# Modulation dot products on the vector engine: ordering of the discarded product buffer, its placement in scratch, and the interleaving of modulation and weight-slab loads during the first FFN

A Trainium2 kernel in raw Bass, reviewed for correctness before it was run.

## The reference

~~~python
import jax
import jax.numpy as jnp
from jax import lax
import numpy as np
D_MODEL = 1024
BATCH = 1
SEQ = 512
DEPTH = 2
GRID_W = 64
CTX_LEN = 256
HEAD_DIM = 128
A_Q_HEADS = 4
A_KV_HEADS = 2
B_Q_HEADS = 4
B_KV_HEADS = 2
A_GROUP = A_Q_HEADS // A_KV_HEADS
B_GROUP = B_Q_HEADS // B_KV_HEADS
A_QW = A_Q_HEADS * HEAD_DIM
A_KVW = A_KV_HEADS * HEAD_DIM
B_QW = B_Q_HEADS * HEAD_DIM
B_KVW = B_KV_HEADS * HEAD_DIM
ATTN_SECTIONS = (A_QW, A_KVW, A_KVW, B_QW, B_KVW, B_KVW)
ATTN_IN = A_QW + 2 * A_KVW + B_QW + 2 * B_KVW
ATTN_MIX = A_QW + B_QW
ATTN_SCALE = HEAD_DIM ** -0.5
Q_BLOCK = 128
WINDOW = 128
ROPE_THETA = 10000.0
ROPE_AXIS_DIM = HEAD_DIM // 2
GLA_HEADS = 4
GLA_KEY_DIM = D_MODEL // 2
GLA_VAL_DIM = D_MODEL
GLA_DK = GLA_KEY_DIM // GLA_HEADS
GLA_DV = GLA_VAL_DIM // GLA_HEADS
GLA_IN = 2 * GLA_KEY_DIM + 2 * GLA_VAL_DIM
GLA_GATE_RANK = 16
GLA_GATE_NORM = 16.0
GLA_CHUNK = 64
D_FF = 2816
CONV_W = 3
N_ATTN_LAYERS = (DEPTH + 1) // 2
N_GLA_LAYERS = DEPTH // 2
DEEPNORM_ALPHA = (2 * DEPTH) ** 0.25
DEEPNORM_BETA = (8 * DEPTH) ** -0.25
EPS = 1e-6
kernel_name = 'hybrid_diffusion_trunk'
def layer_norm(x, g, b):
    xf = x.astype(jnp.float32)
    mu = jnp.mean(xf, axis=-1, keepdims=True)
    var = jnp.mean(jnp.square(xf - mu), axis=-1, keepdims=True)
    return ((xf - mu) * lax.rsqrt(var + EPS) * g + b).astype(x.dtype)
def rms_norm(x, g):
    xf = x.astype(jnp.float32)
    return (xf * lax.rsqrt(jnp.mean(jnp.square(xf), axis=-1, keepdims=True) + EPS) * g).astype(x.dtype)
def to_heads(z, n_heads, head_dim):
    b, t, _ = z.shape
    return z.reshape(b, t, n_heads, head_dim).transpose(0, 2, 1, 3)
def from_heads(z):
    b, h, t, d = z.shape
    return z.transpose(0, 2, 1, 3).reshape(b, t, h * d)
def merge_groups(o):
    b, hk, g, t, d = o.shape
    return from_heads(o.reshape(b, hk * g, t, d))
def axial_rope_tables(rows):
    row = jnp.repeat(jnp.arange(rows, dtype=jnp.float32), GRID_W)
    col = jnp.tile(jnp.arange(GRID_W, dtype=jnp.float32), rows)
    inv_freq = jnp.power(ROPE_THETA, -jnp.arange(ROPE_AXIS_DIM // 2, dtype=jnp.float32) * 2.0 / ROPE_AXIS_DIM)
    ang = jnp.concatenate([row[:, None] * inv_freq, col[:, None] * inv_freq], axis=-1)
    return jnp.cos(ang), jnp.sin(ang)
def apply_rope(z, cos, sin):
    zf = z.astype(jnp.float32)
    z1, z2 = zf[..., :HEAD_DIM // 2], zf[..., HEAD_DIM // 2:]
    return jnp.concatenate([z1 * cos - z2 * sin, z1 * sin + z2 * cos], axis=-1).astype(z.dtype)
def scores(q, k):
    return jnp.einsum('bhgqd,bhkd->bhgqk', q, k).astype(jnp.float32) * ATTN_SCALE
def ada_modulation(cond, w, b):
    return jnp.split(jax.nn.silu(cond) @ w + b, 6, axis=-1)
def attn_project(h, w_in, q_norm, k_norm, rope):
    p = h @ w_in
    parts, off = [], 0
    for width in ATTN_SECTIONS:
        parts.append(p[..., off:off + width])
        off += width
    aq, ak, av, bq, bk, bv = parts
    aq = rms_norm(to_heads(aq, A_Q_HEADS, HEAD_DIM), q_norm)
    ak = rms_norm(to_heads(ak, A_KV_HEADS, HEAD_DIM), k_norm)
    av = to_heads(av, A_KV_HEADS, HEAD_DIM)
    bq = to_heads(bq, B_Q_HEADS, HEAD_DIM)
    bk = to_heads(bk, B_KV_HEADS, HEAD_DIM)
    bv = to_heads(bv, B_KV_HEADS, HEAD_DIM)
    if rope is not None:
        cos, sin = rope
        aq, ak, bq, bk = [apply_rope(z, cos, sin) for z in (aq, ak, bq, bk)]
    b, _, t, _ = aq.shape
    aq = aq.reshape(b, A_KV_HEADS, A_GROUP, t, HEAD_DIM)
    bq = bq.reshape(b, B_KV_HEADS, B_GROUP, t, HEAD_DIM)
    return aq, ak, av, bq, bk, bv
def dense_attention(q, k, v):
    p = jax.nn.softmax(scores(q, k), axis=-1)
    return jnp.einsum('bhgqk,bhkd->bhgqd', p.astype(v.dtype), v)
def global_attention_latent(q, k_lat, v_lat, k_ctx, v_ctx):
    b, hk, g, n, d = q.shape
    nb = n // Q_BLOCK
    k_all = jnp.concatenate([k_lat, k_ctx], axis=2)
    v_all = jnp.concatenate([v_lat, v_ctx], axis=2)
    q_blocks = jnp.moveaxis(q.reshape(b, hk, g, nb, Q_BLOCK, d), 3, 0)
    o = lax.map(lambda qb: dense_attention(qb, k_all, v_all), q_blocks)
    return jnp.moveaxis(o, 0, 3).reshape(b, hk, g, n, d)
def window_attention_latent(q, k_lat, v_lat, k_ctx, v_ctx, sink):
    b, hk, g, n, d = q.shape
    nb = n // Q_BLOCK
    def bands(z):
        zp = jnp.pad(z, ((0, 0), (0, 0), (Q_BLOCK, Q_BLOCK), (0, 0))).reshape(b, hk, nb + 2, Q_BLOCK, d)
        return jnp.concatenate([zp[:, :, :-2], zp[:, :, 1:-1], zp[:, :, 2:]], axis=3)
    kb, vb = bands(k_lat), bands(v_lat)
    qb = q.reshape(b, hk, g, nb, Q_BLOCK, d)
    s_band = jnp.einsum('bhgnqd,bhnkd->bhgnqk', qb, kb).astype(jnp.float32) * ATTN_SCALE
    q_pos = jnp.arange(nb)[:, None, None] * Q_BLOCK + jnp.arange(Q_BLOCK)[None, :, None]
    k_pos = jnp.arange(nb)[:, None, None] * Q_BLOCK - Q_BLOCK + jnp.arange(3 * Q_BLOCK)[None, None, :]
    valid = (jnp.abs(k_pos - q_pos) <= WINDOW) & (k_pos >= 0) & (k_pos < n)
    s_band = jnp.where(valid, s_band, -jnp.inf)
    s_ctx = jnp.einsum('bhgnqd,bhcd->bhgnqc', qb, k_ctx).astype(jnp.float32) * ATTN_SCALE
    s_sink = jnp.broadcast_to(sink.astype(jnp.float32).reshape(1, hk, g, 1, 1, 1), s_ctx.shape[:-1] + (1,))
    p = jax.nn.softmax(jnp.concatenate([s_band, s_ctx, s_sink], axis=-1), axis=-1).astype(v_lat.dtype)
    n_band = 3 * Q_BLOCK
    n_ctx = k_ctx.shape[2]
    o = (jnp.einsum('bhgnqk,bhnkd->bhgnqd', p[..., :n_band], vb)
         + jnp.einsum('bhgnqc,bhcd->bhgnqd', p[..., n_band:n_band + n_ctx], v_ctx))
    return o.reshape(b, hk, g, n, d)
def sink_attention_context(q, k, v, sink):
    b, hk, g, t, d = q.shape
    s = scores(q, k)
    s_sink = jnp.broadcast_to(sink.astype(jnp.float32).reshape(1, hk, g, 1, 1), (b, hk, g, t, 1))
    p = jax.nn.softmax(jnp.concatenate([s, s_sink], axis=-1), axis=-1)[..., :-1]
    return jnp.einsum('bhgqk,bhkd->bhgqd', p.astype(v.dtype), v)
def attn_mixer(h_lat, h_ctx, w_in, q_norm, k_norm, sink, w_out, rope, need_ctx):
    aq, ak, av, bq, bk, bv = attn_project(h_lat, w_in, q_norm, k_norm, rope)
    caq, cak, cav, cbq, cbk, cbv = attn_project(h_ctx, w_in, q_norm, k_norm, None)
    o_a = global_attention_latent(aq, ak, av, cak, cav)
    o_b = window_attention_latent(bq, bk, bv, cbk, cbv, sink)
    y_lat = jnp.concatenate([merge_groups(o_a), merge_groups(o_b)], axis=-1) @ w_out
    y_ctx = None
    if need_ctx:
        co_a = dense_attention(caq, cak, cav)
        co_b = sink_attention_context(cbq, cbk, cbv, sink)
        y_ctx = jnp.concatenate([merge_groups(co_a), merge_groups(co_b)], axis=-1) @ w_out
    return y_lat, y_ctx
def gla_project(h, w_in, w_a1, w_a2, b_a):
    b, t, _ = h.shape
    p = h @ w_in
    q = p[..., :GLA_KEY_DIM]
    k = p[..., GLA_KEY_DIM:2 * GLA_KEY_DIM]
    v = p[..., 2 * GLA_KEY_DIM:2 * GLA_KEY_DIM + GLA_VAL_DIM]
    g = p[..., 2 * GLA_KEY_DIM + GLA_VAL_DIM:]
    q = to_heads(q, GLA_HEADS, GLA_DK) * (GLA_DK ** -0.5)
    k = to_heads(k, GLA_HEADS, GLA_DK)
    v = to_heads(v, GLA_HEADS, GLA_DV)
    low = jnp.einsum('btd,zdr->zbtr', h, w_a1)
    logits = jnp.einsum('zbtr,zrk->zbtk', low, w_a2) + b_a[:, None, None, :]
    log_decay = jax.nn.log_sigmoid(logits.astype(jnp.float32)) / GLA_GATE_NORM
    log_decay = log_decay.reshape(2, b, t, GLA_HEADS, GLA_DK).transpose(0, 1, 3, 2, 4)
    return q, k, v, g, log_decay
def gla_chunk_scan(q, k, v, log_decay, s0):
    b, h, t, dk = q.shape
    dv = v.shape[-1]
    nc = t // GLA_CHUNK
    def chunks(z):
        return jnp.moveaxis(z.astype(jnp.float32).reshape(b, h, nc, GLA_CHUNK, z.shape[-1]), 2, 0)
    lower = jnp.tril(jnp.ones((GLA_CHUNK, GLA_CHUNK), dtype=bool))[:, :, None]
    def step(state, inp):
        qc, kc, vc, lc = inp
        cum = jnp.cumsum(lc, axis=2)
        rel = jnp.where(lower, cum[:, :, :, None, :] - cum[:, :, None, :, :], -jnp.inf)
        attn = jnp.einsum('bhtd,bhsd,bhtsd->bhts', qc, kc, jnp.exp(rel))
        last = cum[:, :, -1:, :]
        out = attn @ vc + jnp.einsum('bhtd,bhdv->bhtv', qc * jnp.exp(cum), state)
        state = (jnp.exp(last[:, :, 0, :, None]) * state
                 + jnp.einsum('bhsd,bhsv->bhdv', kc * jnp.exp(last - cum), vc))
        return state, out
    s_fin, out = lax.scan(step, s0.astype(jnp.float32), (chunks(q), chunks(k), chunks(v), chunks(log_decay)))
    out = jnp.moveaxis(out, 0, 2).reshape(b, h, t, dv)
    return out.astype(v.dtype), s_fin
def gla_output(o, g, head_norm, w_out):
    o = from_heads(rms_norm(o, head_norm))
    return (o * jax.nn.silu(g)) @ w_out
def gla_mixer(h_lat, h_ctx, w_in, w_a1, w_a2, b_a, head_norm, w_out, need_ctx):
    flip = lambda z: jnp.flip(z, axis=2)
    q, k, v, g, ld = gla_project(h_lat, w_in, w_a1, w_a2, b_a)
    cq, ck, cv, cg, cld = gla_project(h_ctx, w_in, w_a1, w_a2, b_a)
    s0 = jnp.zeros((q.shape[0], GLA_HEADS, GLA_DK, GLA_DV), jnp.float32)
    co_f, cs_f = gla_chunk_scan(cq, ck, cv, cld[0], s0)
    co_b, cs_b = gla_chunk_scan(flip(cq), flip(ck), flip(cv), flip(cld[1]), s0)
    o_f, _ = gla_chunk_scan(q, k, v, ld[0], cs_f)
    o_b, _ = gla_chunk_scan(flip(q), flip(k), flip(v), flip(ld[1]), cs_b)
    y_lat = gla_output(o_f + flip(o_b), g, head_norm, w_out)
    y_ctx = None
    if need_ctx:
        y_ctx = gla_output(co_f + flip(co_b), cg, head_norm, w_out)
    return y_lat, y_ctx
def conv_ffn(h, w_up, conv_w, conv_b, w_down):
    t = h.shape[1]
    u = h @ w_up
    half = CONV_W // 2
    up = jnp.pad(u, ((0, 0), (half, half), (0, 0)))
    acc = conv_b + conv_w[0] * up[:, 0:t]
    for j in range(1, CONV_W):
        acc = acc + conv_w[j] * up[:, j:j + t]
    gate, val = jnp.split(acc, 2, axis=-1)
    return (jax.nn.silu(gate) * val) @ w_down
def setup_inputs(seed: int = 0) -> dict:
    key = jax.random.key(seed)
    ks = jax.random.split(key, 23)
    def nrm(k, shape, scale):
        return jax.random.normal(k, shape, jnp.float32) * scale
    d, f = D_MODEL, D_FF
    na, ng = N_ATTN_LAYERS, N_GLA_LAYERS
    return {
        'x': nrm(ks[0], (BATCH, SEQ, d), 1.0),
        'c': nrm(ks[1], (BATCH, d), 1.0),
        'ctx': nrm(ks[2], (BATCH, CTX_LEN, d), 1.0),
        'c_ctx': nrm(ks[3], (d,), 1.0),
        'ada_w': nrm(ks[4], (DEPTH, d, 6 * d), 0.5 * d ** -0.5),
        'ada_b': nrm(ks[5], (DEPTH, 6 * d), 0.01),
        'ln_g': 1.0 + nrm(ks[6], (DEPTH, 2, d), 0.02),
        'ln_b': nrm(ks[7], (DEPTH, 2, d), 0.02),
        'ffn_w_up': nrm(ks[8], (DEPTH, d, 2 * f), d ** -0.5),
        'ffn_conv_w': nrm(ks[9], (DEPTH, CONV_W, 2 * f), CONV_W ** -0.5),
        'ffn_conv_b': nrm(ks[10], (DEPTH, 2 * f), 0.01),
        'ffn_w_down': nrm(ks[11], (DEPTH, f, d), DEEPNORM_BETA * f ** -0.5),
        'attn_w_in': nrm(ks[12], (na, d, ATTN_IN), d ** -0.5),
        'attn_q_norm': 1.0 + nrm(ks[13], (na, HEAD_DIM), 0.02),
        'attn_k_norm': 1.0 + nrm(ks[14], (na, HEAD_DIM), 0.02),
        'attn_sink': nrm(ks[15], (na, B_Q_HEADS), 0.5),
        'attn_w_out': nrm(ks[16], (na, ATTN_MIX, d), DEEPNORM_BETA * ATTN_MIX ** -0.5),
        'gla_w_in': nrm(ks[17], (ng, d, GLA_IN), d ** -0.5),
        'gla_w_a1': nrm(ks[18], (ng, 2, d, GLA_GATE_RANK), d ** -0.5),
        'gla_w_a2': nrm(ks[19], (ng, 2, GLA_GATE_RANK, GLA_KEY_DIM), GLA_GATE_RANK ** -0.5),
        'gla_b_a': 1.0 + nrm(ks[20], (ng, 2, GLA_KEY_DIM), 0.5),
        'gla_head_norm': 1.0 + nrm(ks[21], (ng, GLA_DV), 0.02),
        'gla_w_out': nrm(ks[22], (ng, GLA_VAL_DIM, d), DEEPNORM_BETA * GLA_VAL_DIM ** -0.5),
    }
def reference(x, c, ctx, c_ctx, ada_w, ada_b, ln_g, ln_b, ffn_w_up, ffn_conv_w, ffn_conv_b, ffn_w_down,
              attn_w_in, attn_q_norm, attn_k_norm, attn_sink, attn_w_out,
              gla_w_in, gla_w_a1, gla_w_a2, gla_b_a, gla_head_norm, gla_w_out):
    rows = x.shape[1] // GRID_W
    rope = axial_rope_tables(rows)
    h, hc = x, ctx
    for i in range(DEPTH):
        need_ctx = i < DEPTH - 1
        sh1, sc1, g1, sh2, sc2, g2 = [m[:, None, :] for m in ada_modulation(c, ada_w[i], ada_b[i])]
        csh1, csc1, cg1, csh2, csc2, cg2 = ada_modulation(c_ctx, ada_w[i], ada_b[i])
        a_lat = h * (1 + sc1) + sh1
        a_ctx = hc * (1 + csc1) + csh1
        j = i // 2
        if i % 2 == 0:
            y, yc = attn_mixer(a_lat, a_ctx, attn_w_in[j], attn_q_norm[j], attn_k_norm[j], attn_sink[j],
                               attn_w_out[j], rope, need_ctx)
        else:
            y, yc = gla_mixer(a_lat, a_ctx, gla_w_in[j], gla_w_a1[j], gla_w_a2[j], gla_b_a[j],
                              gla_head_norm[j], gla_w_out[j], need_ctx)
        h = layer_norm(DEEPNORM_ALPHA * h + g1 * y, ln_g[i, 0], ln_b[i, 0])
        f = conv_ffn(h * (1 + sc2) + sh2, ffn_w_up[i], ffn_conv_w[i], ffn_conv_b[i], ffn_w_down[i])
        h = layer_norm(DEEPNORM_ALPHA * h + g2 * f, ln_g[i, 1], ln_b[i, 1])
        if need_ctx:
            hc = layer_norm(DEEPNORM_ALPHA * hc + cg1 * yc, ln_g[i, 0], ln_b[i, 0])
            fc = conv_ffn(hc * (1 + csc2) + csh2, ffn_w_up[i], ffn_conv_w[i], ffn_conv_b[i], ffn_w_down[i])
            hc = layer_norm(DEEPNORM_ALPHA * hc + cg2 * fc, ln_g[i, 1], ln_b[i, 1])
    return h
_drawn_inputs = setup_inputs
def setup_inputs(seed=0):
    import zlib
    import numpy as np
    out = dict(_drawn_inputs(seed))
    spreads = {}
    factors = {'ctx': 4.134,
     'c_ctx': 3.07,
     'ada_b': 8.0,
     'ffn_conv_b': 25.443,
     'attn_q_norm': 8.0,
     'attn_k_norm': 8.0,
     'attn_sink': 64.0,
     'gla_w_a1': 3.751,
     'gla_w_a2': 3.864,
     'gla_b_a': 3.005,
     'gla_head_norm': 46.752}
    for name, (base, spread) in spreads.items():
        noise = np.random.default_rng([zlib.crc32(name.encode()), seed]).standard_normal(out[name].shape)
        drawn = base * np.exp(spread * noise) if base else spread * noise
        out[name] = jnp.asarray(drawn.astype(out[name].dtype))
    for name, factor in factors.items():
        out[name] = (out[name] * factor).astype(out[name].dtype)
    return out
~~~

## The kernel before

This version failed with a data race:

~~~text
RaceCondition: Single-core race (core 0)
WRITE(junk_a_86) without proper synchronization with prior op WRITE(junk_a_86) which is DVE instruction #5, but this WRITE is only synchronized with DVE instructions through #0.
Prior Instruction I-9073 : DVE TENSOR_TENSOR_REDUCE wait:S[ada_first1]>=16 out=[dt.float32@junk_a_86_set:[[1024, 128], [1, 1024]], dt.float32@ada_raw_76_set:[[8, 128], [1, 1]]] in=[dt.float32@ada_w1_63_set:[[2048, 128], [1, 1024]], dt.float32@cond_rep_73_set:[[2048, 128], [1, 1024]], 0, 1] isa_opcode=174 verify=True op_name=TENSOR_TENSOR_REDUCE rd1_en=True subdim=0 shape=CustomDveShape.TTSS imm2=0.0 row=1 perf_max=0 stateful=False 
Current Instruction I-9075 : DVE TENSOR_TENSOR_REDUCE out=[dt.float32@junk_a_86_set:[[1024, 128], [1, 1024]], dt.float32@ada_raw_76_set+2:[[8, 128], [1, 1]]] in=[dt.float32@ada_w1_63_set+1024:[[2048, 128], [1, 1024]], dt.float32@cond_rep_73_set:[[2048, 128], [1, 1024]], 0, 1] isa_opcode=174 verify=True op_name=TENSOR_TENSOR_REDUCE rd1_en=True subdim=0 shape=CustomDveShape.TTSS imm2=0.0 row=1 perf_max=0 stateful=False 
~~~

Parts that the change does not touch are left out, as marked.

~~~python
from contextlib import ExitStack, nullcontext
import concourse.bass as bass
from concourse import mybir
FP32 = mybir.dt.float32
FP32R = mybir.dt.float32r
ALU = mybir.AluOpType
ACT = mybir.ActivationFunctionType
AX = mybir.AxisListType
P = 128
D_MODEL = 1024
KT = D_MODEL // P
LAT = 512
CTX = 256
TOK = LAT + CTX
GRID_W = 64
HEAD_DIM = 128
WINDOW = 128
N_HEADS = 4
N_KV = 2
D_FF = 2816
FT = D_FF // P
FF_GROUPS = (8, 8, 6)
CONV_W = 3
GLA_HEADS = 4
GLA_RANK = 16
GLA_CHUNK = 128
GLA_LEVELS = 7
ATTN_SCALE = HEAD_DIM ** -0.5
ALPHA = 4 ** 0.25
EPS = 1e-6
ROPE_THETA = 10000.0
MASKED = -1e30
ATTN_COLS = [0, 1, 2, 3, 4, 5, 8, 9, 10, 11, 12, 13, 6, 7, 14, 15]
HEAD_OF = {"aq": 0, "ak": 4, "bq": 6, "bk": 10, "av": 12, "bv": 14}
N_ATTN_IN = 16
S_ATTN_OUT = N_ATTN_IN
S_FFN0 = S_ATTN_OUT + KT
N_FFN = 2 * FT + KT * len(FF_GROUPS)
S_GLA = S_FFN0 + N_FFN
N_GLA_ALL = 1 + 4 + 8
N_GLA_LAT = 4 + 8
S_GLA_OUT = S_GLA + N_GLA_ALL + N_GLA_LAT
S_FFN1 = S_GLA_OUT + KT
S_LAST_UP = S_FFN0 + 2 * (FF_GROUPS[0] + FF_GROUPS[1]) + 2 * KT
N_SLABS = S_FFN1 + N_FFN
ADA_TILES = 48
SH1, SC1, G1, SH2, SC2, G2 = range(0, ADA_TILES, KT)
FIRST_PAIRS = [(first + 2 * m) // 2 for m in range(KT // 2) for first in (SH1, SC1)]
VEC_WIDTHS = [("cond", 2 * KT), ("ada_b", 2 * ADA_TILES), ("ln_g", 4 * KT), ("ln_b", 4 * KT),
              ("conv_w", 2 * CONV_W * 2 * FT), ("conv_b", 2 * 2 * FT), ("q_norm", 1), ("k_norm", 1),
              ("sink", N_HEADS), ("b_a", 2 * GLA_HEADS), ("head_norm", 2), ("eps", 1)]
VEC = {}
# ... lines 53 to 56 left out
N_VEC = _at
class Order:
    def __init__(self, engine, sem):
        self.engine, self.sem, self.n, self.extra = engine, sem, 0, 0
    def mark(self, instruction):
        instruction.then_inc(self.sem, 1)
        self.n += 1
        return self.n + self.extra
    def wait(self, value=None):
        self.engine.wait_ge(self.sem, self.n + self.extra if value is None else value)
    def enter(self, i, per):
        self.extra, self.start, self.per = i * per, self.n, per
    def leave(self, count):
        assert self.n - self.start == self.per, (self.n - self.start, self.per)
        self.n, self.extra = self.start + self.per * count, 0
def trunk(nc, x_in, vec_in, rep_in, slabs_in, first_in, ada_in, rope_in, band_in, eye_in, a2_in, level_in, out):
    ctx = ExitStack()
    with ctx:
# ... lines 75 to 98 left out
        vec = place("vec", [N_VEC])
        mods = place("mods", [2, ADA_TILES, 2])
        cond = place("cond", [KT, 2])
        cond_rep_at = top[0]
        cond_rep = place("cond_rep", [2, KT * P])
        mean_w = place("mean_w", [1])
        ones = place("ones", [1])
        ada_raw = place("ada_raw", [2, 2, 2])
        eye = place("eye", [P])
        sums_at = top[0]
        place("chunk_sums", [4 * GLA_HEADS * 6 + 16])
        fused = place("fused", [2, KT, 2])
        small = place("small", [4, 6])
        free_at = top[0]
        assert free_at < nc.sbuf_usable_end
        def scratch(at, *shapes, dtype=FP32):
            got = []
            for name, shape in shapes:
                size = 4
                for n in shape:
                    size *= n
                got.append(nc.alloc_sbuf_tensor_at(name, [P, *shape], dtype, offset=at))
                at += (size + 31) // 32 * 32
            assert at <= nc.sbuf_usable_end, (shapes, at, nc.sbuf_usable_end)
            return got, at
        [qkv], _ = scratch(hid_at, ("qkv", [N_ATTN_IN, TOK]))
        [rope, square_a, rope_c, rope_s, junk_a, band], _ = scratch(
            free_at, ("rope", [2, LAT]), ("square_a", [3, TOK]), ("rope_c", [2, LAT]), ("rope_s", [2, LAT]),
            ("junk_a", [KT * P]), ("band", [3 * P]))
        [v_tok, row, head_r, probs, probs_t], _ = scratch(
            free_at, ("v_tok", [TOK // P, 4 * P]), ("row", [8, 8]), ("head_r", [6, TOK // P]), ("probs", [2, TOK]),
            ("probs_t", [2, TOK]))
        [sum1, sum2, tmp, acc_g, acc_v, hid_f, sq_t], _ = scratch(
            free_at, ("sum1", [TOK]), ("sum2", [TOK]), ("tmp", [2, TOK]), ("acc_g", [TOK]), ("acc_v", [TOK]),
            ("hid_f", [TOK]), ("sq_t", [2, TOK]))
        [mod_t], _ = scratch(free_at + 2 * 4 * TOK, ("mod_t", [4, TOK]))
        [junk_f], _ = scratch(free_at, ("junk_f", [KT * P]))
        [gla_v, cum], _ = scratch(hid_at, ("gla_v", [TOK // P, 8 * P]), ("cum", [2, GLA_HEADS, TOK]))
        [a2, restart], _ = scratch(ada_at, ("a2", [2, GLA_HEADS * P]), ("restart", [TOK]))
        [gla_g], _ = scratch(ada_at, ("gla_g", [KT, LAT]))
        [gla_k, gla_q], gla_at = scratch(free_at, ("gla_k", [GLA_HEADS, TOK]), ("gla_q", [GLA_HEADS, LAT]))
        [soft], _ = scratch(gla_at, ("soft", [2, TOK]))
        [clipped, low], _ = scratch(cond_rep_at, ("clipped", [TOK]), ("low", [TOK]))
        [v_turn], _ = scratch(gla_at, ("v_turn", [2, TOK]))
        [k_out], k_out_end = scratch(cond_rep_at, ("k_out", [TOK]))
        level = nc.alloc_sbuf_tensor_at("level", [P, 2 * GLA_LEVELS, P], mybir.dt.uint8, offset=k_out_end)
        [q_in0], q_in_end = scratch(k_out_end + 2 * GLA_LEVELS * P, ("q_in0", [LAT]))
        assert q_in_end <= cond_rep_at + 8 * KT * P
        [q_in1, o_buf], _ = scratch(gla_at, ("q_in1", [LAT]), ("o_buf", [2, LAT]))
        q_in = [q_in0, q_in1]
        both_b = nc.alloc_sbuf_tensor_at("both_b", [P, 2, LAT], FP32, offset=raw_at + 3 * 4 * KT * P)
        k_tok = nc.alloc_sbuf_tensor_at("k_tok", [P, 5, P], FP32, offset=raw_at)
        [level_f], _ = scratch(gla_at, ("level_f", [2 * GLA_LEVELS, P]))
        [chunk_sum, decay], _ = scratch(sums_at, ("chunk_sum", [2, GLA_HEADS, 6]), ("decay", [2, GLA_HEADS, 6]))
        [o_hi2, o_lo2], at = scratch(x_at, ("o_hi2", [KT, LAT]), ("o_lo2", [KT, LAT]), dtype=FP32R)
        [pairs, fade, both_a, o_r], _ = scratch(
            at, ("pairs", [2, LAT]), ("fade", [4, LAT]), ("both_a", [1, LAT]), ("o_r", [LAT]))
        pm = [ctx.enter_context(nc.psum_tensor(f"pm{j}", [P, 1024], FP32)) for j in range(4)]
        names = ["split_hi", "split_lo", "slab_done", "psum_free", "ada_done", "ada_taken", "rep_in", "rep_done",
                 "vec_in", "const_in", "cond_done", "ones_done", "x_ready",
                 "hid_ready", "act_seq", "dve_seq", "pool_seq", "out_done", "ssq_done", "squared", "normed",
                 "roped", "rope_p", "v_turned", "v_copied", "score_done", "shift_done", "exp_done",
                 "probs_done", "turned", "turn_copied", "pv_done", "pv_copied", "o_hi", "residual", "summed",
                 "stat_done", "h_ready", "mod_f", "x_hi_done", "centred", "std_done", "lin_done", "silu_done",
# ... lines 163 to 169 left out
        sem = {n: ctx.enter_context(nc.semaphore(n)) for n in names}
        raw_in = [ctx.enter_context(nc.semaphore(f"raw_in{j}")) for j in range(4)]
        ada_in_sem = [ctx.enter_context(nc.semaphore(f"ada_in{j}")) for j in range(2)]
        x_loaded = [ctx.enter_context(nc.semaphore(f"x_loaded{j}")) for j in range(KT // 2)]
        ada_first = [ctx.enter_context(nc.semaphore(f"ada_first{j}")) for j in range(8)]
# ... lines 175 to 185 left out
        HALVES = ((0, LAT), (LAT, TOK))
        LEVELS = 1 + 2 * GLA_LEVELS
        SCAN = ((4, 5, 0, 1, 2), (5, 4, 3, 2, 1))
        STATE = ((3, 0, 1, 2, 3), (0, 3, 2, 1, 0))
# ... lines 190 to 211 left out
        def _(sp):
            sp.dma_start(vec[:, :], vec_in).then_inc(sem["vec_in"], 16)
            sp.dma_start(cond_rep[:, :, :], rep_in).then_inc(sem["rep_in"], 16)
            def slab_load(s, slot):
                if not (isinstance(s, int) and s < 4):
                    sp.wait_ge(sem["split_lo"], s - 3)
                sp.dma_start(raw[slot][:, :], slabs_in[s]).then_inc(raw_in[slot], 16)
            def ada_load(n, slot, taken=None):
                sp.wait_ge(sem["ada_taken"], n - 1 if taken is None else taken)
                sp.dma_start(ada_w[slot][:, :, :].rearrange("p a b -> p (a b)"), ada_in[n]).then_inc(ada_in_sem[slot], 16)
            for m in range(KT // 2):
                for j in (2 * m + 1, 2 * m):
                    sp.dma_start(ada_w[j][:, :, :].rearrange("p a b -> p (a b)"), (first_in[m] if j % 2 == 0 else ada_in[FIRST_PAIRS[j]])).then_inc(
                        ada_first[j], 16)
                    if j % 2 == 1:
                        sp.dma_start(h_res[:, 2 * m:2 * m + 2, :], x_in[:, 2 * m:2 * m + 2, :]).then_inc(x_loaded[m], 16)
                slab_load(m, m)
            sp.dma_start(rope[:, :, :], rope_in).then_inc(sem["const_in"], 16)
            for u in range(4):
                slab_load(4 + u, u)
            for n in range(2):
                ada_load(8 + n, n)
            with sp.Fori(2, 4) as i:
                for u in range(4):
                    slab_load(4 * i + u, u)
                    if u % 2 == 0:
                        ada_load(2 * i + 6 + u // 2, u // 2)
            for u in range(4):
                slab_load(16 + u, u)
            sp.dma_start(eye[:, :], eye_in).then_inc(sem["const_in"], 16)
            sp.dma_start(band[:, :], band_in).then_inc(sem["const_in"], 16)
            ada_load(14, 0)
            for n in range(15, 20):
                ada_load(n, 0, n)
            ada_load(20, 0, 20), ada_load(21, 1, 20)
            for u in range(4):
                slab_load(20 + u, u)
            with sp.Fori(0, 12) as i:
                for u in range(4):
                    slab_load(4 * i + u + S_FFN0, u)
                    if u % 2 == 1:
                        ada_load(2 * i + u // 2 + 22, u // 2)
            for i in range(18, 23):
                for u in range(4):
                    slab_load(4 * i + u, u)
                    if i == 18 and u % 2 == 1:
                        ada_load(46 + u // 2, u // 2)
            sp.wait_ge(sem["ada_taken"], ADA_TILES)
            sp.dma_start(a2[0:2 * GLA_RANK, :, :], a2_in).then_inc(sem["a2_in"], 16)
            with sp.Fori(23, 29) as i:
                for u in range(4):
                    slab_load(4 * i + u, u)
            sp.wait_ge(sem["v_copied"], TOK // P + 8)
            sp.dma_start(level_f[:, :, :], level_in).then_inc(sem["level_in"], 16)
            for u in range(3):
                slab_load(4 * 29 + u, u)
            sp.wait_ge(sem["gram_done"], LEVELS * GLA_HEADS)
            slab_load(4 * 29 + 3, 3)
            sp.wait_ge(sem["s_prod"], 2 * GLA_HEADS)
            with sp.Fori(30, N_SLABS // 4) as i:
                for u in range(4):
                    slab_load(4 * i + u, u)
            slab_load(N_SLABS - 1, (N_SLABS - 1) % 4)
            for n in range(KT):
                sp.wait_ge(sem["h_ready"], 3 * KT + n + 1)
                sp.dma_start(out[:, n, :], h_res[:, n, 0:LAT]).then_inc(sem["out_done"], 16)
            sp.wait_ge(sem["out_done"], 16 * KT)
        @block.tensor
        def _(pe):
            def slab(base, i, u, hi, lo, tokens, tiles=KT, ready=None, value=0):
                s = base + u + i * 4
                slot, out_p = (base + u) % 2, pm[(base + u) % 2]
                pe.wait_ge(sem["split_lo"], s + 1)
                if not (isinstance(s, int) and s < 2):
# ... lines 286 to 332 left out
            def first_shift(m):
                pe.wait_ge(ada_first[2 * m], 16)
                if m >= 2:
                    pe.wait_ge(sem["ada_taken"], 2 * m - 3)
                for half in range(2):
                    for k in range(KT):
                        last = pe.matmul(ada_bank(m)[:, 2 * half:2 * half + 2],
                                         ada_w[2 * m][:, half, k * P:(k + 1) * P],
                                         cond[:, k, :], start=(k == 0), stop=(k == KT - 1))
                last.then_inc(sem["ada_done"], 1)
# ... lines 343 to 354 left out
            for s in range(2, 8):
                slab(0, 0, s, x_hi, x_lo, TOK)
                head_squares(s - 2)
            with pe.Fori(2, 4) as i:
                for u in range(4):
                    slab(0, i, u, x_hi, x_lo, TOK)
# ... lines 361 to 432 left out
            stats(0)
            def ffn(base, layer, tokens):
                s = base
                for g, tiles in enumerate(FF_GROUPS):
# ... lines 437 to 579 left out
        def _(act):
# ... lines 581 to 598 left out
            act.wait_ge(sem["rep_in"], 16)
            act.activation(cond_rep[:, :, :], cond_rep[:, :, :], ACT.Silu).then_inc(sem["rep_done"], 1)
            def modulate(n, first, tokens, scale, shift):
                act.wait_ge(sem["x_ready"], first + n - 3)
# ... lines 603 to 656 left out
            first_res = [0]
            def residual_phase(base, layer, part, tokens, norm=None):
                act.wait_ge(sem["ada_taken"], 12 if base == S_ATTN_OUT else 24 * (layer + 1))
                def evacuate(s, i, u, src):
                    n = i * 4 + u
# ... lines 662 to 700 left out
            norm_phase(0, TOK)
            def ffn(base, layer, tokens):
                s0 = base
                done = FT * layer
# ... lines 705 to 737 left out
            def softplus(h):
# ... lines 739 to 745 left out
                for j in both_ways:
                    act.wait_ge(sem["abs_done"], j + 1)
                    order.mark(act.activation(soft[:, j % 2, :], soft[:, j % 2, :], ACT.Exp, scale=-1.0))
                order.wait()
                for j in both_ways:
                    act.activation(soft[:, j % 2, :], soft[:, j % 2, :], ACT.Ln, bias=1.0).then_inc(sem["log_done"], 1)
# ... lines 752 to 755 left out
            act.wait_ge(sem["ld_done"], 2 * GLA_HEADS)
            with act.Fori(0, 2) as i:
                def take_value(s, i, u, src):
                    act.wait_ge(sem["v_turned"], TOK // P + u - 1 + 4 * i)
# ... lines 760 to 775 left out
            for u in range(4):
                step(S_GLA + N_GLA_ALL, 0, u, take_query)
            with act.Fori(0, 2) as i:
                for u in range(4):
                    step(S_GLA + N_GLA_ALL + 4, i, u, take_gate)
            INV = 1.0 / 16.0
# ... lines 782 to 859 left out
            output_std(GLA_HEADS - 1)
            copy_rms(GLA_HEADS - 1)
            finish_head(GLA_HEADS - 1)
            residual_phase(S_GLA_OUT, 1, G1, LAT, norm=2)
            norm_phase(2, LAT)
            ffn(S_FFN1, 1, LAT)
            norm_phase(3, LAT)
        @block.vector
        def _(dve):
            order = Order(dve, sem["dve_seq"])
            def rest(s, nxt, i=0):
                dve.wait_ge(sem["split_hi"], s + 1)
                dve.tensor_tensor(w_lo[nxt % 2][:, :], raw[nxt % 4][:, :], w_hi[nxt % 2][:, :].bitcast(FP32),
                                  ALU.subtract).then_inc(sem["split_lo"], 1)
            def step(base, i, u, evacuate=None, first=False):
                s = base + u + 4 * i
                if first:
                    evacuate(s, i, u, pm[(base + u) % 2])
                if not (isinstance(s, int) and s + 2 >= N_SLABS):
                    rest(s + 2, base + u + 2)
                if evacuate is not None and not first:
                    evacuate(s, i, u, pm[(base + u) % 2])
            dve.memset(mean_w[:, :], 1.0 / D_MODEL).then_inc(sem["ones_done"], 1)
            dve.memset(ones[:, :], 1.0).then_inc(sem["ones_done"], 1)
            dve.memset(acc_g[:, 0:1], 0.0).then_inc(sem["acc_free"], 1)
            def row_dots(weights, to, junk):
                for half in range(2):
                    for c in range(2):
                        last = dve.tensor_tensor_reduce(junk[:, :] if c == 0 else weights[:, half, :], weights[:, half, :],
                                                        cond_rep[:, c, :], 1.0, 0.0, ALU.mult, ALU.add, to[:, half, c:c + 1])
                order.mark(last)
                order.wait()
            def take_pair(tile, src, scale=False):
                got = mods[:, :, :, :].rearrange("p l n c -> p (l n) c")[:, bass.ds(tile, 2), :]
                bias = col("ada_b", tile, 2).unsqueeze(2).to_broadcast([P, 2, 2])
                dve.scalar_tensor_tensor(got, src, 1.0 if scale else 0.0, bias, ALU.add, ALU.add).then_inc(
                    sem["ada_taken"], 1)
            def ada_pair(n, buffer, count, junk):
                dve.wait_ge(ada_in_sem[buffer], 16 * count)
                row_dots(ada_w[buffer], ada_raw[:, buffer, :, :], junk)
                take_pair(2 * n, ada_raw[:, buffer, :, :])
            dve.wait_ge(sem["vec_in"], 16)
            dve.tensor_scalar(col("sink", 0, N_HEADS), col("sink", 0, N_HEADS), -1.0, None, ALU.mult).then_inc(
                sem["sink_done"], 1)
            dve.wait_ge(sem["cond_done"], 1)
            dve.wait_ge(sem["rep_done"], 1)
            for n in range(KT):
                m = n // 2
                if n % 2 == 0:
                    dve.wait_ge(ada_first[2 * m + 1], 16)
                    row_dots(ada_w[2 * m + 1], ada_raw[:, m % 2, :, :], junk_a)
                    if m == 1:
                        for s in range(2):
                            rest(s, s)
                    dve.wait_ge(sem["ada_done"], m + 1)
                    take_pair(2 * FIRST_PAIRS[n], ada_bank(m).rearrange("p (a b) -> p a b", b=2))
                else:
                    take_pair(2 * FIRST_PAIRS[n], ada_raw[:, m % 2, :, :], scale=True)
                if n % 2 == 1:
                    dve.wait_ge(sem["ada_taken"], n + 1)
                    dve.wait_ge(x_loaded[n // 2], 16)
                    for m in (n - 1, n):
                        if m >= 4:
                            dve.wait_ge(sem["x_ready"], m - 3)
                        for c, (a, b) in enumerate(HALVES):
                            last = dve.tensor_scalar(mod_t[:, m % 4, a:b], h_res[:, m, a:b], mods[:, 0, SC1 + m, c:c + 1],
                                                     mods[:, 0, SH1 + m, c:c + 1], ALU.mult, ALU.add)
                        last.then_inc(sem["mod_f"], 1)
            def rotate(h):
# ... lines 929 to 933 left out
                if h < 6:
# ... lines 935 to 941 left out
                    dve.wait_ge(sem["squared"], h + 1)
                    order.mark(dve.tensor_scalar(qkv[:, h, LAT:TOK], qkv[:, h, LAT:TOK], g, None, ALU.mult))
                else:
                    dve.tensor_tensor(rope_s[0:64, b, :], z[64:128, :], rope[64:128, 1, :], ALU.mult)
                    dve.tensor_tensor(rope_s[64:128, b, :], z[0:64, :], rope[0:64, 1, :], ALU.mult)
                    dve.tensor_tensor(rope_c[:, b, :], z, rope[:, 0, :], ALU.mult).then_inc(sem["rope_p"], 1)
                dve.wait_ge(sem["rope_p"], h + 1)
                dve.tensor_tensor(z, rope_c[:, b, :], rope_s[:, b, :], ALU.add).then_inc(sem["roped"], 1)
            for s in range(N_ATTN_IN):
                step(0, 0, s)
# ... lines 952 to 958 left out
            dve.wait_ge(sem["std_done"], 1)
            order.mark(dve.reciprocal(head_r[:, :, :], head_r[:, :, :]))
            order.wait()
            dve.tensor_scalar(head_r[:, 0:N_HEADS, :], head_r[:, 0:N_HEADS, :], ATTN_SCALE, None, ALU.mult).then_inc(
                sem["rms_done"], 1)
# ... lines 964 to 980 left out
            def shift(n):
# ... lines 982 to 984 left out
                dve.wait_ge(sem["score_done"], n + 1)
                order.mark(dve.tensor_reduce(r[:, 0:1], pm[n % 2][:, 0:width], AX.X, ALU.max))
                order.wait()
                if u["sink"] is None:
                    dve.tensor_scalar(r[:, 1:2], r[:, 0:1], unit_scale(u), -1.0, ALU.mult, ALU.mult).then_inc(
# ... lines 990 to 993 left out
            def normalise(n):
# ... lines 995 to 999 left out
                if u["sink"] is not None:
                    dve.wait_ge(sem["exp_sink"], sum(x["sink"] is not None for x in UNITS[:n + 1]))
                    order.mark(dve.tensor_tensor(r[:, 5:6], r[:, 2:3], r[:, 3:4], ALU.add))
                    order.wait()
                    total = r[:, 5:6]
                order.mark(dve.reciprocal(r[:, 6:7], total))
                order.wait()
                dve.tensor_scalar(probs[:, n % 2, 0:width], probs[:, n % 2, 0:width], r[:, 6:7], None,
                                  ALU.mult).then_inc(sem["probs_done"], 1)
# ... lines 1009 to 1019 left out
            done = [0]
            def residual_phase(base, tokens, scale, norm=None, beside=None, per=0):
                first = done[0]
                if norm is not None:
                    order.mark(dve.memset(sum1[:, 0:tokens], 0.0))
                    order.wait()
                def evacuate(s, i, u, src):
                    n = 4 * i + u
                    dve.wait_ge(sem["psum_free"], s + 1)
                    dve.scalar_tensor_tensor(tile_of(n, tokens), tile_of(n, tokens), scale,
                                             tmp[:, u % 2 if not isinstance(n, int) else n % 2, 0:tokens],
                                             ALU.mult, ALU.add).then_inc(sem["residual"], 1)
                    if norm is not None:
                        dve.wait_ge(sem["residual"], first + n + 1)
                        if not (isinstance(n, int) and norm == 0 and n == 0):
                            dve.wait_ge(sem["added"], KT * norm + n)
                        dve.tensor_tensor(sum1[:, 0:tokens], sum1[:, 0:tokens], tile_of(n, tokens), ALU.add).then_inc(
                            sem["added"], 1)
                if base + KT == N_SLABS or base == S_ATTN_OUT:
# ... lines 1039 to 1041 left out
                else:
                    with dve.Fori(0, 2) as i:
                        order.enter(i, per)
                        for u in range(4):
                            step(base, i, u, evacuate, first=norm is not None and u == 3)
# ... lines 1047 to 1050 left out
            def fuse(c):
                g, b = col("ln_g", KT * c, KT), col("ln_b", KT * c, KT)
                layer, scale, shift_ = ((0, SC2, SH2), (1, SC1, SH1), (1, SC2, SH2))[c]
                dve.wait_ge(sem["ada_taken"], (20, 48, 48)[c])
                for k in range(2):
                    for out_, gain in ((0, g), (1, b)):
                        last = dve.scalar_tensor_tensor(fused[:, out_, :, k], mods[:, layer, scale:scale + KT, k], 1.0, gain,
                                                        ALU.add, ALU.mult)
                order.mark(last)
                order.wait()
                order.mark(dve.tensor_tensor(fused[:, 1, :, :], fused[:, 1, :, :],
                                             mods[:, layer, shift_:shift_ + KT, :], ALU.add))
                order.wait()
            def norm_phase(c, tokens):
                g, b = col("ln_g", KT * c, KT), col("ln_b", KT * c, KT)
# ... lines 1066 to 1068 left out
                dve.wait_ge(sem["mean_done"], c + 1)
                order.mark(dve.tensor_tensor(small[:, 1, 0:n], small[:, 0, 0:n], small[:, 0, 0:n], ALU.mult))
                order.wait()
                dve.tensor_tensor(small[:, 1, 0:n], pm[2][:, 6:6 + n], small[:, 1, 0:n], ALU.subtract).then_inc(
                    sem["var_done"], 1)
# ... lines 1074 to 1078 left out
                        dve.tensor_tensor(h_res[:, n, 0:tokens], h_res[:, n, 0:tokens], spread_m(0, tokens),
                                          ALU.subtract).then_inc(sem["less_mean"], 1)
                    if n == 2:
                        dve.wait_ge(sem["spread"], 2 * c + 2)
                    if n >= 2:
                        dve.wait_ge(sem["less_mean"], KT * c + n - 1)
                        dve.tensor_tensor(h_res[:, n - 2, 0:tokens], h_res[:, n - 2, 0:tokens], spread_r(0, tokens),
                                          ALU.mult).then_inc(sem["centred"], 1)
                if c == 3:
                    return
                for n in range(KT):
                    dve.wait_ge(sem["mod_f"], KT * (c + 1) + n + 1)
                    dve.wait_ge(sem["centred"], KT * c + n + 1)
                    dve.tensor_scalar(h_res[:, n, 0:tokens], h_res[:, n, 0:tokens], g[:, n:n + 1], b[:, n:n + 1],
                                      ALU.mult, ALU.add).then_inc(sem["h_ready"], 1)
                dve.wait_ge(sem["h_ready"], KT * (c + 1))
            fuse(0)
            residual_phase(S_ATTN_OUT, TOK, ALPHA, norm=0)
            norm_phase(0, TOK)
            def ffn(base, layer, tokens):
                s0 = base
                done = FT * layer
                for g, tiles in enumerate(FF_GROUPS):
                    def beside(i, u):
                        if layer == 0 and u % 2 == 1 and (g < 2 or (s0 == S_LAST_UP and i < 2)):
                            ada_pair(20 + (s0 - S_FFN0) // 2 + u // 2 + 2 * i, u // 2,
                                     (10, 4)[u // 2] + (s0 - S_FFN0) // 4 + i, junk_f)
                    per = 2 if layer == 0 and g < 2 else 0
                    unrolled = layer == 0 and g == 2
                    with nullcontext(0) if unrolled else dve.Fori(0, tiles // 2) as i0:
                      for i in range(tiles // 2) if unrolled else (i0,):
                        if not unrolled:
                            order.enter(i, 4 + per)
                        for u in range(4):
                            def evacuate(s, i, u, src):
                                j = sum(FF_GROUPS[:g]) + 2 * i + u // 2
                                tile = j + FT * (u % 2)
                                pair = done + 2 * i + u // 2
                                acc = (acc_g, acc_v)[u % 2]
                                before = vec[:, bass.ds(VEC["conv_w"] + 2 * FT * (CONV_W * layer) + tile, 1)]
                                after = vec[:, bass.ds(VEC["conv_w"] + 2 * FT * (CONV_W * layer + 2) + tile, 1)]
                                dve.wait_ge(sem["lin_done"], 2 * pair + u % 2 + 1)
                                halves = HALVES if tokens == TOK else HALVES[:1]
                                for a, b in halves:
                                    last = dve.scalar_tensor_tensor(acc[:, a + 1:b], src[:, a:b - 1], before, acc[:, a + 1:b],
                                                                    ALU.mult, ALU.add)
                                order.mark(last)
                                order.wait()
                                for a, b in halves:
                                    last = dve.scalar_tensor_tensor(acc[:, a:b - 1], src[:, a + 1:b], after, acc[:, a:b - 1],
                                                                    ALU.mult, ALU.add)
                                last.then_inc(sem["psum_free"], 1)
                                if u % 2 == 1:
                                    dve.wait_ge(sem["psum_free"], s + 1)
                                    dve.wait_ge(sem["silu_done"], pair + 1)
# ... lines 1134 to 1145 left out
                    s0 += 2 * tiles
                    if layer == 0 and g == 2:
                        fuse(1)
                    residual_phase(s0, tokens, ALPHA if g == 0 else 1.0, norm=None if g < 2 else 1 + 2 * layer,
                                   beside=beside, per=per)
                    s0 += KT
            ffn(S_FFN0, 0, TOK)
            norm_phase(1, TOK)
            order.mark(dve.memset(restart[:, :], 1.0))
            order.wait()
            order.mark(dve.memset(chunks(restart[:, :])[:, :, 0:1], 0.0))
            def decays(j):
                z, h = j // GLA_HEADS, j % GLA_HEADS
                dve.wait_ge(sem["abs_done"], j + 1)
                if j >= 1:
                    dve.wait_ge(sem["ld_done"], j)
                order.mark(dve.tensor_scalar(clipped[:, :], pm[2 + j % 2][:, 0:TOK], col("b_a", j), 0.0, ALU.add, ALU.min))
                order.wait()
                dve.wait_ge(sem["log_done"], j + 1)
                order.mark(dve.tensor_tensor(clipped[:, :], clipped[:, :], soft[:, j % 2, :], ALU.subtract))
                order.wait()
                order.mark(dve.tensor_tensor_scan(cum[:, z, h, :], restart[:, :], clipped[:, :], 0.0, ALU.mult, ALU.add))
                order.wait()
                last = dve.tensor_copy(chunk_sum[:, z, h, :].unsqueeze(2), chunks(cum[:, z, h, :])[:, :, P - 1:P])
                if z == 1:
                    order.mark(last)
                    order.wait()
                    last = dve.tensor_tensor(cum[:, z, h, :], cum[:, z, h, :], clipped[:, :], ALU.subtract)
                last.then_inc(sem["ld_done"], 1)
            step(S_GLA, 0, 0)
            for n in range(GLA_HEADS):
                step(S_GLA, 0, n + 1)
                decays(2 * n)
                decays(2 * n + 1)
            with dve.Fori(0, 2) as i:
                for u in range(4):
                    step(S_GLA + 1 + GLA_HEADS, i, u)
            with dve.Fori(0, 3) as i:
                for u in range(4):
                    step(S_GLA + N_GLA_ALL, i, u)
# ... lines 1186 to 1208 left out
            def scan(q):
# ... lines 1210 to 1213 left out
                for j in range(5):
# ... lines 1215 to 1218 left out
                    else:
                        dve.wait_ge(sem["s_done"], n)
                        c = SCAN[z][j]
                        dve.scalar_tensor_tensor(dst, state(z, STATE[z][j - 1]), decay[:, z, h, c:c + 1], src,
                                                 ALU.mult, ALU.add).then_inc(sem["s_done"], 1)
            def query_diff(h):
                if h >= 1:
# ... lines 1226 to 1274 left out
        def _(pool):
# ... lines 1276 to 1281 left out
            low_part(0, TOK)
            def row_dots(weights, products, to):
                for c in range(2):
                    order.mark(pool.tensor_tensor(products[:, :, :], weights[:, :, :],
                                                  cond_rep[:, c, :].unsqueeze(1).to_broadcast([P, 2, KT * P]), ALU.mult))
                    order.wait()
                    width = KT * P // 2
                    while width > 1:
                        order.mark(pool.tensor_tensor(products[:, :, 0:width], products[:, :, 0:width],
                                                      products[:, :, width:2 * width], ALU.add))
                        order.wait()
                        width //= 2
                    order.mark(pool.tensor_tensor(to[:, :, c:c + 1], products[:, :, 0:1], products[:, :, 1:2], ALU.add))
                    order.wait()
            def ada_pair(n, count):
                pool.wait_ge(ada_in_sem[0], 16 * count)
                row_dots(ada_w[0], ada_w[1], ada_raw[:, 0, :, :])
                got = mods[:, 0, 2 * n:2 * n + 2, :]
                pool.tensor_tensor(got, ada_raw[:, 0, :, :],
                                   col("ada_b", 2 * n, 2).unsqueeze(2).to_broadcast([P, 2, 2]), ALU.add).then_inc(
                    sem["ada_taken"], 1)
            for s in range(N_ATTN_IN):
# ... lines 1304 to 1308 left out
            def sums_phase(c, tokens):
                order.mark(pool.memset(sum2[:, 0:tokens], 0.0))
                order.wait()
                for n in range(KT):
                    pool.wait_ge(sem["squared_h"], KT * c + n + 1)
                    if n >= 1:
                        pool.wait_ge(sem["summed"], KT * c + n)
                    pool.tensor_tensor(sum2[:, 0:tokens], sum2[:, 0:tokens], sq_t[:, n % 2, 0:tokens],
                                       ALU.add).then_inc(sem["summed"], 1)
            pool.wait_ge(sem["ada_taken"], 14)
            for n in range(14, 20):
# ... lines 1320 to 1366 left out
UNITS, OUTS = [], []
# ... lines 1368 to 1396 left out
UNITS_B = sum(u["sink"] is not None for u in UNITS)
def _slabs(attn_w_in, attn_w_out, gla_w_in, gla_w_a1, gla_w_out, ffn_w_up, ffn_w_down):
    import numpy as np
    def cut(w, n, rows=None):
# ... lines 1401 to 1403 left out
        return full.reshape(KT, P, P).transpose(1, 0, 2).reshape(P, KT * P)
    def ffn(layer):
        got, first = [], 0
        for tiles in FF_GROUPS:
# ... lines 1408 to 1432 left out
def build(nc, arrays):
    args = [nc.dram_tensor(n, a.shape, mybir.dt.from_np(a.dtype), kind="ExternalInput").ap() for n, a in arrays.items()]
    args.append(nc.dram_tensor("out", [P, KT, LAT], FP32, kind="ExternalOutput").ap())
# ... lines 1436 to 1473 left out
~~~

## The change

Pairs 20 to 47 of the modulation vectors are computed as row dot products on the vector engine, two weight tiles at a time, beside the slab pipeline of the first FFN. The change orders the two writes of the discarded product within one pair through the vector engine's own sequence semaphore, and raises the per-trip count of the loops to match. It also moves the FFN-phase discard buffer away from the running sums and onto the squares buffer, which is idle at that time. The sync queue now issues the loads of pairs 21 to 47 later among the slab loads, so that no pair load waits for vector work that needs a slab queued behind it.

~~~diff
--- before.py
+++ after.py
@@ -131,9 +131,9 @@
         [sum1, sum2, tmp, acc_g, acc_v, hid_f, sq_t], _ = scratch(
             free_at, ("sum1", [TOK]), ("sum2", [TOK]), ("tmp", [2, TOK]), ("acc_g", [TOK]), ("acc_v", [TOK]),
             ("hid_f", [TOK]), ("sq_t", [2, TOK]))
         [mod_t], _ = scratch(free_at + 2 * 4 * TOK, ("mod_t", [4, TOK]))
-        [junk_f], _ = scratch(free_at, ("junk_f", [KT * P]))
+        [junk_f], _ = scratch(free_at + 7 * 4 * TOK, ("junk_f", [KT * P]))
         [gla_v, cum], _ = scratch(hid_at, ("gla_v", [TOK // P, 8 * P]), ("cum", [2, GLA_HEADS, TOK]))
         [a2, restart], _ = scratch(ada_at, ("a2", [2, GLA_HEADS * P]), ("restart", [TOK]))
         [gla_g], _ = scratch(ada_at, ("gla_g", [KT, LAT]))
         [gla_k, gla_q], gla_at = scratch(free_at, ("gla_k", [GLA_HEADS, TOK]), ("gla_q", [GLA_HEADS, LAT]))
@@ -242,21 +242,27 @@
             sp.dma_start(band[:, :], band_in).then_inc(sem["const_in"], 16)
             ada_load(14, 0)
             for n in range(15, 20):
                 ada_load(n, 0, n)
-            ada_load(20, 0, 20), ada_load(21, 1, 20)
+            ada_load(20, 0, 20)
             for u in range(4):
                 slab_load(20 + u, u)
-            with sp.Fori(0, 12) as i:
+            for u in range(4):
+                slab_load(S_FFN0 + u, u)
+            ada_load(21, 1, 20)
+            for u in range(4):
+                slab_load(S_FFN0 + 4 + u, u)
+            ada_load(22, 0)
+            with sp.Fori(2, 12) as i:
                 for u in range(4):
                     slab_load(4 * i + u + S_FFN0, u)
                     if u % 2 == 1:
-                        ada_load(2 * i + u // 2 + 22, u // 2)
-            for i in range(18, 23):
+                        ada_load(2 * i + u // 2 + 19, 1 - u // 2)
+            for i in range(12, 17):
                 for u in range(4):
-                    slab_load(4 * i + u, u)
-                    if i == 18 and u % 2 == 1:
-                        ada_load(46 + u // 2, u // 2)
+                    slab_load(4 * i + u + S_FFN0, u)
+                    if u % 2 == 1 and 2 * i + u // 2 + 19 < ADA_TILES:
+                        ada_load(2 * i + u // 2 + 19, 1 - u // 2)
             sp.wait_ge(sem["ada_taken"], ADA_TILES)
             sp.dma_start(a2[0:2 * GLA_RANK, :, :], a2_in).then_inc(sem["a2_in"], 16)
             with sp.Fori(23, 29) as i:
                 for u in range(4):
@@ -883,11 +889,14 @@
             dve.memset(ones[:, :], 1.0).then_inc(sem["ones_done"], 1)
             dve.memset(acc_g[:, 0:1], 0.0).then_inc(sem["acc_free"], 1)
             def row_dots(weights, to, junk):
                 for half in range(2):
-                    for c in range(2):
-                        last = dve.tensor_tensor_reduce(junk[:, :] if c == 0 else weights[:, half, :], weights[:, half, :],
-                                                        cond_rep[:, c, :], 1.0, 0.0, ALU.mult, ALU.add, to[:, half, c:c + 1])
+                    w = weights[:, half, :]
+                    if half == 1:
+                        order.wait(junk_written)
+                    junk_written = order.mark(dve.tensor_tensor_reduce(
+                        junk[:, :], w, cond_rep[:, 0, :], 1.0, 0.0, ALU.mult, ALU.add, to[:, half, 0:1]))
+                    last = dve.tensor_tensor_reduce(w, w, cond_rep[:, 1, :], 1.0, 0.0, ALU.mult, ALU.add, to[:, half, 1:2])
                 order.mark(last)
                 order.wait()
             def take_pair(tile, src, scale=False):
                 got = mods[:, :, :, :].rearrange("p l n c -> p (l n) c")[:, bass.ds(tile, 2), :]
@@ -1102,9 +1111,9 @@
                     def beside(i, u):
                         if layer == 0 and u % 2 == 1 and (g < 2 or (s0 == S_LAST_UP and i < 2)):
                             ada_pair(20 + (s0 - S_FFN0) // 2 + u // 2 + 2 * i, u // 2,
                                      (10, 4)[u // 2] + (s0 - S_FFN0) // 4 + i, junk_f)
-                    per = 2 if layer == 0 and g < 2 else 0
+                    per = 6 if layer == 0 and g < 2 else 0
                     unrolled = layer == 0 and g == 2
                     with nullcontext(0) if unrolled else dve.Fori(0, tiles // 2) as i0:
                       for i in range(tiles // 2) if unrolled else (i0,):
                         if not unrolled:
~~~

## The check

The check is the build for the chip, then a run in the instruction-level simulator with its race detector on. The run must end, and the outputs must be finite and agree with the reference within bounds. The ways it can end:

A. it passes
B. a data race: two accesses to the same memory (SBUF, PSUM or DRAM) that nothing orders, a PSUM bank conflict among them
C. a semaphore race: a wait that different increments can meet, or an increment or clear that is not ordered with a wait and can change what the wait sees
D. deadlock or hang: instructions wait on each other for ever, whether the build finds the cycle, the simulator stops, or the run times out
E. NaN or inf turns up in an output or on the way
F. wrong values: finite, but they differ from the reference by more than the check allows
G. a read of memory that was never written or still holds another tile's data, or an access out of bounds
H. the build refuses the kernel: no space, an operand or instruction that the hardware rules do not allow, or a check of the builder such as low-precision accumulation
I. the chip stops the program with an error

## The review, before the run

**The reported race.** In `row_dots`, half 1 now waits with `order.wait(junk_written)` on the mark of half 0's junk write before it writes junk again. The closing `order.mark(last)` and `order.wait()` order the next call. The unmarked in-place product of half 0 precedes `last` in the same queue, so that final wait covers it and its `ada_raw` column. The in-place write of `w` follows a read of `w` on the same engine. The old run passed that very pair (I-9073, then the instruction before I-9075) without complaint.

**Mark counts.** `row_dots` now marks 3 times instead of once. An up-loop trip has two pairs (u = 1 and 3), so 6 marks plus the 4 evacuation marks, which matches `order.enter(i, 4 + per)` with `per = 6`. The residual loops of groups 0 and 1 have only the 6. Group 2 is unrolled, and layer 1 has no pairs. `junk_written` includes `extra`, so it is right on every trip.

**junk_f placement.** The new offset is 7·3072 = 21504, and the buffer ends at 25600. `sq_t` spans 21504 to 27648, and `hid_f` ends at 21504.
- Earlier use: the scalar engine writes `sq_t` and the pool engine reads it in `sums_phase(0)`. The vector engine passes `mean_done` in norm 0 before the first pair, and that statistic depends on the pool sums.
- Later use: `sq_t` is written again for norm 1, from tiles whose `residual` increments follow all 28 pairs in vector order.
- The old place overlapped `sum2`, which the pool engine clears at the head of `sums_phase` with no visible wait. The move removes that hazard.
- `probs_t` (18848 to 24992) and `soft` (from 20480) share these bytes, but in phases well before and after.

**Load counts.** Slot 0 receives 8, 10, 12, 14 to 19, then 20, so pair 20 is its tenth load. Slot 1 receives 9, 11, 13, then 21, its fourth. This agrees with `(10, 4)[u // 2]`. The loop loads odd pairs into slot 1 and even pairs into slot 0. It runs from 23 to 42, and the unrolled tail from 43 to 47. Slabs run from 24 to 91 with none missed, and the next loop starts at 92.

**Deadlock.** For n ≥ 23, load n sits just after slab 2n−13 on the sync queue. The vector engine takes pair n at step 2n−15, whose `rest` needs slab 2n−13, already queued ahead. Load n waits for pair n−2, at step 2n−19, which needs slabs only to 2n−17. Slab 2n−13 itself waits for `split_lo` 2n−16, reached at step 2n−19. No cycle remains.
- Pair 22: its load follows slab 31 and waits for pair 20 at step 25, which needs slab 27. Pair 22 is used at step 29.
- The old order put load 22 before slabs 26 and 27 while it waited for pair 20, which needed slab 26. That order would have hung.

**Buffer reuse.** `ada_load` waits for `n - 1` pairs, so pair n−2 has released the slot. Loads 20 and 21 wait for 20, after the pool engine has finished with `ada_w[1]` as products. `ada_raw[:, 0]` passes from the pool engine to the vector engine through `fuse(0)`'s wait for 20. `a2` waits for all 48 pairs.

**Consumers.** Pairs 20 to 23 hold G2 of layer 0 and are taken by step 31. The scalar engine needs 24 taken at step 40. `fuse(1)` waits for 48, and 12 + 12 + 4 pairs follow the first 20.

**Numerics.** The dot products and bias are unchanged fp32 arithmetic, and nothing reads junk.

**Least trust.** The place is the `junk_f`/`sq_t` overlap together with everything after vector instruction 5. The earlier run stopped there, so the later phases of this version have no evidence from that run. The placement of pairs 8 to 13 and parts of the scalar and pool programs are not shown. A further unordered access there is the main risk.

A 58%, B 20%, C 3%, D 8%, E 1%, F 6%, G 2%, H 2%, I 0%.

Forecast: A.

## The result

The version passed the check. It also gave the right result on a Trainium2 chip.

## Why

**The reported pair.** The earlier run stopped at I-9075, the second write of `junk_a`, because nothing ordered it after the first write, I-9073. Now the first write is marked: `junk_written = order.mark(dve.tensor_tensor_reduce(`. The second half waits for that mark with `order.wait(junk_written)`. The half-1 junk write precedes `last` in the vector queue, and `order.mark(last)` with `order.wait()` closes the call before the next pair writes junk. The two runs decide this point: the old code was stopped there, and the new code passed.

The returned mark is `self.n + self.extra`, and `enter` sets `extra` to `i * per`, so the wait moves with the trip. A wait on `self.n` alone would already be met from the second trip on, and the pair would be unordered again (not run).

**Mark counts.** A pair now marks three times: junk in half 0, junk in half 1, and `last`. In groups 0 and 1 of the first FFN a looped trip has two pairs, at u = 1 and u = 3, hence 6, and an up trip adds four evacuation marks: `order.enter(i, 4 + per)`. With `per` left at 2, the assertion in `leave` would stop the build (not run).

**The discard buffer.** `junk_f` moved from bytes 0–4096 of the scratch, over `sum1` and the first 1024 bytes of `sum2`, to 21504–25600, over `sq_t`. At the old place the pool engine's `pool.memset(sum2[:, 0:tokens], 0.0)` has no wait before it inside `sums_phase`; the lines around its second call are left out, so by the code shown it could have met a junk write (not run). At the new place the earlier use ends with norm 0. The later use starts with the tiles of the first FFN's last residual phase, after all 28 pairs in vector order.

**Load order.** On the old sync queue the order was slab 24, slab 25, load 22, slab 26. On the vector queue, step 24, whose `rest(s + 2, ...)` needs slab 26, precedes pair 20 (trip 0, u = 1). So load 22 waits for pair 20, pair 20 is behind slab 26's split, and slab 26 is behind load 22. That is a cycle by the code, but no run reached it.

In the new order, load 22 follows slab 31, and pair 20 needs nothing past slab 27. From load 23 on, load n follows slab 2n−13. It waits for pair n−2 at step 2n−19, which needs slabs only up to 2n−17.

**Slots.** The loop starts with odd pair 23, so the slot is `1 - u // 2`. Had it stayed `u // 2`, load 23 would have gone into slot 0 after waiting only for pair 21, while pair 22 might still be read there. Pair 23 would then have found load 24 in its slot (not run). The counts agree: pair 20 is the tenth load of slot 0 and pair 21 the fourth of slot 1, as `(10, 4)[u // 2]` asks.

**Not settled.** The three changes ran only together, so the runs show the need for the junk ordering alone. That the old buffer place and the old load order would have failed rests on reading the code. The chain from the statistics to the first pair is confirmed only by the pass as a whole.

## On a chip

A simulator pass does not show real transfer timing: the Trainium skill, "DMA: Bandwidth & Descriptors", says two transfers in flight on one semaphore can fill the awaited count before the first has landed. The code has one semaphore per modulation slot, and `ada_load` waits until the pair last loaded into that slot has been taken before it refills it. This rests on that page and the code, and the chip run gave the right result.

## The review in hindsight

The forecast was right. What decided it was following the reported pair to `order.wait(junk_written)`, then checking that the extra marks fit: "6 marks plus the 4 evacuation marks, which matches `order.enter(i, 4 + per)` with `per = 6`". The queue positions in the deadlock section then closed the larger part of the change with numbers rather than by trust.

Two places are weaker. The list of buffers that share bytes with the new `junk_f` is incomplete. `junk_a` lies on exactly the same bytes (4096 + 9216 + 4096 + 4096 = 21504), and `v_turn`, `level_f`, `q_in1` and `o_buf` also overlap it. All belong to other phases, so the conclusion stands, but "in phases well before and after" names no ordering line even for the two that were listed.

"That order would have hung" is stated flatly. The cycle follows from the code, but the earlier run stopped long before it.

## What to carry to other kernels

A buffer whose contents nobody reads still needs ordered writes: the race detector stopped the earlier version over two writes of a discarded product on one engine. When a helper gains semaphore marks, recount every loop that declares marks per trip, and check that a wait inside the loop carries the trip's offset. When loads of two streams share one queue, write down for each load what it waits for, and check that everything that work needs is queued ahead of it.
